# A change to a kernel

A Trainium2 kernel in raw Bass. Each change is traced through the code before it is run; then its result is given, and at the end why.

## The inputs

From the reference program:

~~~python
D_MODEL = 1024
BATCH = 1
SEQ = 1024
DEPTH = 1
CHUNK = 64
HEAD_DIM = 64
N_BRANCH = 4
BRANCH_WIDTH = D_MODEL // N_BRANCH
CONV_WIDTH = 3
SC_WIDTH = BRANCH_WIDTH
SB_HEADS = BRANCH_WIDTH // HEAD_DIM
SB_WIDTH = SB_HEADS * HEAD_DIM
SB_BLOCK = 128
RW_HEADS = BRANCH_WIDTH // HEAD_DIM
RW_WIDTH = RW_HEADS * HEAD_DIM
RW_DECAY_LORA = 64
RW_A_LORA = 64
RW_GATE_LORA = 128
RW_GN_EPS = 64e-5
RW_DECAY_SCALE = math.exp(-0.5)
SG_GROUPS = 4
SG_WIDTH = BRANCH_WIDTH
SG_GROUP_WIDTH = SG_WIDTH // SG_GROUPS
SG_CHUNK = 128
D_FF = ((8 * D_MODEL // 3 + 127) // 128) * 128
RMS_EPS = 1e-6
LN_EPS = 1e-5
SC_OFF = 0
SB_OFF = SC_OFF + 3 * SC_WIDTH
RW_OFF = SB_OFF + 3 * SB_WIDTH
RW_COLS = 3 * RW_WIDTH + RW_DECAY_LORA + RW_A_LORA + RW_GATE_LORA
SG_OFF = RW_OFF + RW_COLS
GATE_OFF = SG_OFF + 2 * SG_WIDTH
IN_COLS = GATE_OFF + N_BRANCH * D_MODEL
D_MIX = D_MODEL
A_HEAD_DIM = 64
A_HEADS = (D_MIX // 2) // A_HEAD_DIM
A_WIDTH = A_HEADS * A_HEAD_DIM
BLOCK = 128
B_HEADS = 8
def setup_inputs(seed=0):
    out = dict(first_inputs(seed))
    for name, value in second_inputs(seed + 1).items():
        if name != "x":
            out[name + "_2"] = value
    return out
def setup_inputs(seed=0):
    import zlib
    import numpy as np
    out = dict(_drawn_inputs(seed))
    spreads = {}
    factors = {'gate_b': 3.707,
     'rw_w2': 4.082,
     'rw_a0': 7.69,
     'rw_k_k': 8.0,
     'rw_k_a': 6.841,
     'rw_gn_g': 7.526,
     'rw_gn_b': 8.0,
     'sg_ln_g': 8.0,
     'sg_ln_b': 8.0,
     'sg_b': 6.434,
     'ffn_norm_g': 2.807,
     'rel_bias_2': 8.0,
     'norm_gain_2': 6.438,
     'a_q_gain_2': 8.0,
     'a_k_gain_2': 8.0,
     'q_c_gain_2': 8.0,
     'kv_c_gain_2': 8.0,
     'qn_gain_2': 8.0,
     'qr_gain_2': 8.0,
     'kn_gain_2': 8.0,
     'kr_gain_2': 8.0}
    for name, (base, spread) in spreads.items():
        noise = np.random.default_rng([zlib.crc32(name.encode()), seed]).standard_normal(out[name].shape)
        drawn = base * np.exp(spread * noise) if base else spread * noise
        out[name] = jnp.asarray(drawn.astype(out[name].dtype))
    for name, factor in factors.items():
        out[name] = (out[name] * factor).astype(out[name].dtype)
    return out
~~~

## The kernel

This version passes the check below. Parts that the changes do not touch are left out, as marked.

~~~python
import itertools
import math
from contextlib import ExitStack
import numpy as np
import concourse.bass as bass
from concourse import mybir
P = 128
T = 1024
D = 1024
KT = D // P
HALF = 512
NB = T // P
BW = 256
BT = BW // P
C = 64
# ... lines 16 to 117 left out
SEMS = (
    "w_split", "prm_clear", "prm_in", "rel_in", "par_in", "h_ready", "x_out", "gate_ready",
    "y_split", "p_ready", "bias_rows", "bias_out", "at_s", "q_split", "kv_split", "pos_in",
    "at_pt_copied0", "at_pt_copied1", "out_taken", "consts", "wsg_copied", "wsg_ready", "masks", "rk_m", "rk_p", "rk_lv",
# ... lines 122 to 129 left out
    "g_split", "h_split", "bias_p", "n2_sq", "n2_ss", "n2_q", "at_z", "at_o_taken", "at_o",
    "at_p", "at_pt", "at_root", "at_half_gated", "rot", "sines",
# ... lines 132 to 148 left out
def hybrid_layers(nc, x, mix_norm_g, w_in, gate_b, sc_conv_w, sc_out, sb_out, rw_mu, rw_w0, rw_w2,
# ... lines 150 to 158 left out
    with ExitStack() as ctx:
# ... lines 160 to 269 left out
        gated = [at(f"gated{z}", [P, T], F32, H0 + o * K) for z, o in enumerate((52, 32))]
# ... lines 271 to 341 left out
        gp = ctx.enter_context(nc.psum_tensor("gp", [P, 2, T], F32))
# ... lines 343 to 410 left out
            return (sum_0, sum_1, sum_2)[e][:, :]
        def x_scale(e):
            return (up_scale, in_scale, fin_scale)[e][:, :]
        def slot(p):
            if P_FFN <= p < P_IN2 and p % 4 >= 2:
                return sm[:, 2 * (p % 2):2 * (p % 2) + 2, :].rearrange("p a b -> p (a b)")
            if P_BR <= p < P_BR + EARLY:
                return sm[:, 2:4, :].rearrange("p a b -> p (a b)")
            return gp[:, p % 2, :]
        def gate_place(d, n):
            return gate_first if n == 0 and d < 2 else gate_in[n]
        def state_place(ch):
            u = ch // 2 % 4
            return sm[:, ch % 2, :].rearrange("p (f u c) -> p f u c", f=2, u=4)[:, :, u, :]
        def up_bank(p, i):
            return bank((0 if p % 2 else 4) + PRODUCT_BANK[i])
        def up_view(p, m):
            pair = sm[:, 2 * m:2 * m + 2, :].rearrange("p a b -> p (a b)")
            return pair if p % 2 else gp[:, m, :]
        def w_slot(n):
            r = n % WRING
            if r >= 4:
                return [w[:, :] for w in w_more[r - 4]]
            c = slice(HALF * (r % 2), HALF * (r % 2) + HALF)
            return w_hi[:, r // 2, c], w_lo[:, r // 2, c]
        def w_quad(n):
            p, i = divmod(n, 7)
            raw = up_raw[p % 2]
            return (raw[:, 0, 0:HALF], w_sum[0][:, :], w_sum[1][:, :], raw[:, 1, 0:HALF], raw[:, 0, HALF:1024],
                    raw[:, 1, HALF:1024], w_sum[1][:, :])[i]
        def down_tiles(c):
            return 4 if c < 5 else 2
        def slot_frees(p):
            return frees_before(p - 2 if P_FFN + 2 <= p < P_IN2 else p)
        def bank(b):
            if b < 4:
                return sm[:, b, :]
            return gp[:, (b - 4) // 2, HALF * (b % 2):HALF * (b % 2) + HALF]
        PAIRS = 2 * NB
        def sb_chunks(m):
            before = sum(n // 4 + 1 for n in range(m))
            return [(c, before + c) for c in range(m // 4 + 1)]
        def sb_blocks(m, c):
            return [2 * k + hh for k in range(2 * c, min(2 * c + 2, m // 2 + 1)) for hh in range(2)]
        def sb_pieces(step):
            starts = [(m, step - SB_START[m]) for m in range(PAIRS)]
            turns = [(m, step - SB_START[m + 1]) for m in range(PAIRS)]
            return ([(m, c - 1) for m, c in turns if 1 <= c <= m // 4 + 1],
                    [(m, c) for m, c in turns if 0 <= c <= m // 4],
                    [(m, c) for m, c in starts if 0 <= c <= m // 8])
        def sb_scores_through(m, c):
            return sum(2 * (n // 8 + 1) for n in range(m)) + 2 * (c + 1)
        def at_unit(u):
            return u // 8 % 4, BLOCK_ORDER[u % 8]
        def at_place(u):
            return u % 4 if u < UNITS else (0, 3, 2, 1)[u % 4]
        def at_chunks(u):
            before = sum(BLOCK_ORDER[n] // 2 + 1 for n in range(u % 8))
            first = PAIR_CHUNKS * (u // 8) + before
            return [(c, first + c) for c in range(at_unit(u)[1] // 2 + 1)]
        def at_blocks(u, c):
            return [2 * k + hh for k in range(2 * c, min(2 * c + 2, at_unit(u)[1] + 1)) for hh in range(2)]
        def in_tile(n):
            return (c_q[:, n, :] if n < 2 else c_kv[:, :] if n == 2 else k_rope[:, :] if n == 3
# ... lines 475 to 483 stand in the diff
            return small[:, c:c + 2] if hh is None else small[:, c + hh:c + hh + 1]
        @block.sync
        def _(sp):
            wait = Waits(sp, None)
            def load_weights(t):
                if t >= 2:
                    sp.wait_ge(s["w_split"], t - 1)
                for dst, src in weight_dmas(t):
                    sp.dma_start(dst, src).then_inc(s[f"w_loaded{t % 2}"], 16)
            sp.dma_start(mix_row[:, :], mix_norm_g[0].rearrange("(t p) -> t p", p=P)).then_inc(s["x_in0"], 16)
            for tt in range(NB):
                sp.dma_start(x_tok[:, tt, :], x[0, P * tt:P * tt + P, :]).then_inc(x_landed(tt), 16)
            load_weights(0)
            wait("prm_clear")
            rows = [("gate_b", gate_b[0]), ("sc_w", sc_conv_w[0]),
                    ("mu", rw_mu[0]), ("w0", rw_w0[0]), ("a0", rw_a0[0]), ("k_k", rw_k_k[0]),
                    ("k_a", rw_k_a[0]), ("r_k", rw_r_k[0]), ("gn_g", rw_gn_g[0]), ("gn_b", rw_gn_b[0]), ("ffn_g", ffn_norm_g[0]),
                    ("fin_g", final_norm_g), ("g2", norm_gain_2[0]), ("q_c", q_c_gain_2[0]),
                    ("kv_c", kv_c_gain_2[0])]
            for name, a in rows:
                if name == "sc_w":
                    src = a.rearrange("w (t p) -> (w t) p", p=P)
                elif name == "r_k":
                    src = a.rearrange("(t h) p -> t (h p)", h=2)
                else:
                    src = a.rearrange("(t p) -> t p", p=P)
                r = ROWS[name]
                sp.dma_start(prm[r:r + src.shape[0], 0, :], src).then_inc(s["prm_in"], 16)
            for name, a in (("a_q", a_q_gain_2[0]), ("a_k", a_k_gain_2[0]), ("qn", qn_gain_2[0]), ("kn", kn_gain_2[0]),
                            ("qr", qr_gain_2[0]), ("kr", kr_gain_2[0])):
                r, n = ROWS[name], P // a.shape[0]
                sp.dma_start(prm[r:r + 1, 0, :].rearrange("o (n p) -> o n p", n=n),
                             a.rearrange("(o n p) -> o n p", o=1, n=1).to_broadcast([1, n, P // n])) \
                    .then_inc(s["prm_in"], 16)
            sp.dma_start(rel_rows[0:32, :], rel_bias_2).then_inc(s["rel_in"], 16)
            sp.dma_start(buckets[:, :], bucket_table).then_inc(s["rel_in"], 16)
            sp.dma_start(freq[:, :], rope_freq).then_inc(s["par_in"], 16)
            taps = ffn_conv_w[0].rearrange("w (t p) -> (w t) p", p=P)
            sp.dma_start(prm[:, 1, :], taps[0:P]).then_inc(s["prm_in"], 16)
            sp.dma_start(prm[0:4, 2, :], taps[P:P + 4]).then_inc(s["prm_in"], 16)
            for n, a in enumerate((sg_ln_g[0], sg_ln_b[0])):
                sp.dma_start(row_g[:, n, :], a.partition_broadcast(P)).then_inc(s["par_in"], 16)
            sp.dma_start(lora[0:64, 0, :], rw_w2[0]).then_inc(s["par_in"], 16)
            sp.dma_start(lora[64:128, 0, :], rw_a2[0]).then_inc(s["par_in"], 16)
            sp.dma_start(lora[:, 1, :], rw_g2[0]).then_inc(s["par_in"], 16)
            sp.dma_start(sg_bias[:, :], sg_b[0]).then_inc(s["par_in"], 16)
            sp.dma_start(sg_w_raw[:, :, :], sg_w[0].rearrange("g t s -> t g s")).then_inc(s["par_in"], 16)
            load_weights(1)
            wait("x_turned", 2 * NB)
            sp.dma_start(x_spill, x_t[:, :, :]).then_inc(s["x_out"], 16)
            for t in range(2, T_GATE + 2):
                load_weights(t)
                if t == 4:
                    wait("bias_rows")
                    sp.dma_start(bias_spill, bias_vec[:, :]).then_inc(s["bias_out"], 16)
            for g in range(32):
                load_weights(T_GATE + 2 + g)
                sp.wait_ge(s["gate_ready"], g + 1)
                sp.dma_start(gates_spill[g], gate_out[:, g % 2, :]).then_inc(s[f"gate_stored{g % 2}"], 16)
            for t in range(T_RW + 2, T_BR + 2):
                load_weights(t)
            for z in range(2):
                sp.wait_ge(s[f"gate_stored{z}"], 16 * 16)
            def load_gate(d, n):
                if d:
# ... lines 549 to 682 left out
        def _(pool):
# ... lines 684 to 755 left out
            for g in range(32):
                split_weights(T_GATE + 1 + g)
                for step in (2 * g, 2 * g + 1):
                    for m, c in sb_pieces(step)[2]:
# ... lines 760 to 771 left out
            def rk_levels(ft):
                pool.wait_ge(s["rk_m"], ft + 1)
                for n in range(1, 6):
# ... lines 775 to 783 left out
                    pool.tensor_tensor(m_lv[n % 2][:, :, :, :].rearrange("p h u c -> p (h u) c"),
                                       m_t[:, :, :, :].rearrange("p h u c -> p (h u) c"),
                                       masks[:, 3 + n, :].unsqueeze(1).to_broadcast([P, NCH, C]),
# ... lines 787 to 789 left out
            for ft in range(2):
                ends = small[:, 32 + 16 * ft:48 + 16 * ft].rearrange("p (u q) -> p q u", q=2)
                for q in range(2):
                    ins = pool.tensor_tensor(s_step[ft][:, q], masks[:, 0, :].unsqueeze(1).to_broadcast([P, NB, C]),
                                             ends[:, q].unsqueeze(2).to_broadcast([P, NB, C]), ALU.mult)
# ... lines 795 to 800 left out
            for q, (d, n) in enumerate(MERGE_ORDER):
# ... lines 802 to 816 left out
                pool.tensor_tensor(merged[:, d % 2, :], merged[:, d % 2, :], gated[q % 2][:, :], ALU.add) \
# ... lines 818 to 824 left out
            turn = rope_turn[:, :].rearrange("p (b h c) -> p b h c", b=4, h=2)
            select(turn[:, :, 1, :], [[-32, 4], [-1, 16]], 0, 1, ALU.not_equal, 1.0)
            select(turn[:, :, 0, :], [[-32, 4], [-1, 16]], -16, 1, ALU.not_equal, -1.0)
# ... lines 828 to 895 left out
            for j in range(4):
                pool.wait_ge(s["at_o_taken"], UNITS + NB * (j + 1))
# ... lines 898 to 902 left out
        def _(pe):
# ... lines 904 to 948 left out
            for i in range(2 * NB):
# ... lines 950 to 954 left out
                for k in range(4):
                    mm = pe.transpose(bank(4 + i % 4)[:, P * k:P * k + P],
# ... lines 957 to 1063 left out
            for g in range(32):
# ... lines 1065 to 1067 left out
                for half in range(2):
# ... lines 1069 to 1072 left out
                    outputs, turns, scores = sb_pieces(2 * g + half)
# ... lines 1074 to 1077 left out
                    for m, c in scores:
# ... lines 1079 to 1121 left out
            def rk_products(ft, o, lhs, rhs):
                for u in range(NB):
                    for q in range(2):
                        for hh in range(2):
                            c = slice(P * u + C * q, P * u + C * q + C)
                            mm = pe.matmul(bank(o + hh)[part(q), C * u:C * u + C], lhs[part(hh), c], rhs[part(hh), c],
# ... lines 1128 to 1147 left out
            def rk_turn(n):
# ... lines 1149 to 1155 left out
                for tt in range(NB):
                    mm = pe.transpose(gp[:, 1, P * tt:P * tt + P], src[:, P * tt:P * tt + P], ident[:, :])
                mm.then_inc(s["rk_tok_t"], 1)
            def rk_post(kind, ft, z):
                for u in range(NB):
                    for hh in range(2):
                        for q in range(2):
                            tokens = gp[part(q), z, HALF * hh + C * u:HALF * hh + C * u + C]
                            states = gp[part(hh), z, HALF * q + C * u:HALF * q + C * u + C]
                            o, l, r = {
# ... lines 1166 to 1168 left out
                                "step": (states, xa[ft][part(q), hh, u, :], b_tok[ft][part(q), u, part(hh)]),
# ... lines 1170 to 1173 left out
            def rk_post_0(place):
# ... lines 1175 to 1183 left out
                elif place == 3:
                    pe.wait_ge(s["rk_post0"], 2)
                    rk_post("step", 0, 1)
# ... lines 1187 to 1193 left out
            def rk_rounds(ft, beside):
                pe.wait_ge(s["rk_mats_taken"], 5 * ft + 3)
                for n in range(1, 6):
                    z = 5 * ft + n - 1
                    pe.wait_ge(s["rk_lv"], z + 1)
                    for hh in range(2):
                        if n > 1:
                            pe.wait_ge(s["rk_x_added"], 2 * z - 1 + hh)
                        for u in range(NB):
                            for q in range(2):
                                mm = pe.matmul(bank(hh)[part(q), C * u:C * u + C], m_lv[n % 2][part(q), hh, u, :],
# ... lines 1205 to 1207 left out
                    for hh in range(2):
# ... lines 1209 to 1211 left out
                        for u in range(NB):
                            c = slice(C * u, C * u + C)
                            if n < 5:
                                for q in range(2):
                                    pe.matmul(bank(2 + hh)[part(q), c], inv_t[ft][part(q), hh, u, :],
                                              m_p[part(q), hh, u, :], start=True, stop=True, skip_group_check=True)
                            for q in range(2):
                                mm = pe.matmul(bank(4 + hh)[part(q), c], m_p[part(q), hh, u, :],
# ... lines 1220 to 1244 left out
            def rk_local(ch):
# ... lines 1246 to 1257 left out
                for ft in range(2):
                    for hh in range(2):
                        o = gp[part(hh), ft, HALF * q + C * u:HALF * q + C * u + C]
# ... lines 1261 to 1284 left out
            rk_post("step", 1, 1)
# ... lines 1286 to 1291 left out
            for ch in range(1, NCH):
# ... lines 1293 to 1302 left out
                for ft in range(2):
                    for hh in range(2):
                        mm = pe.matmul(gp[part(hh), ft, HALF * q + C * u:HALF * q + C * u + C], s_all[part(hh), ch, ft, :],
# ... lines 1306 to 1377 left out
                        hi, lo = g_tile[c % 2][k]
                        for half in range(2):
                            cols = slice(HALF * half, HALF * half + HALF)
                            o = slot(p)[:, cols]
                            pe.matmul(o, wh, hi[:, cols], start=(k == 0), stop=False)
                            pe.matmul(o, wh, lo[:, cols], start=False, stop=False)
                            mm = pe.matmul(o, wl, hi[:, cols], start=False, stop=(k == n - 1))
                    mm.then_inc(s["p_ready"], 1)
            def turn_rope(view, place):
                for half in range(2):
                    c = slice(HALF * half, HALF * half + HALF)
                    mm = pe.matmul(sm[:, place + half, :], rope_turn[:, :], view[:, c], start=True, stop=True)
                mm.then_inc(s["rot"], 1)
            wait("quads")
            for n in range(24):
                if n == 0:
                    follow(T_IN2, P_IN2, h_hi, h_lo, "h_split", 1)
                    for z in range(2):
                        pe.wait_ge(s[f"p_free{z}"], frees_before(P_IN2 + z))
                    x_sums(1)
                else:
                    whole(T_IN2 + n, P_IN2 + n, h_hi, h_lo)
                if n == 5:
                    x_sums(2)
                i = n - 1
                if 0 <= i < 12:
                    pe.wait_ge(s["n2_sq"], i + 1)
                    if i >= 2:
                        pe.wait_ge(s["n2_rt"], i - 1)
                    which = ones if i < 3 else quad_ones if i == 3 else head_ones
                    for half in range(2):
                        mm = pe.matmul(sm[:, half, :], which[:, :], nsq[:, HALF * half:HALF * half + HALF],
                                       start=(i != 1), stop=(i != 0), skip_group_check=True)
                    mm.then_inc(s["n2_ss"], 1)
                elif 12 <= i < 16:
                    p = P_IN2 + i
                    pe.wait_ge(s[f"p_free{p % 2}"], frees_before(p) + 1)
                    if i == 12:
                        pe.wait_ge(s["root"], 3)
                    else:
                        pe.wait_ge(s["v_taken"], 8 + i - 12)
                    for tt in range(NB):
                        mm = pe.transpose(sm[:, 2 + tt // 4, P * (tt % 4):P * (tt % 4) + P],
                                          vt_2[:, i - 12, P * tt:P * tt + P], ident[:, :])
                    mm.then_inc(s["v_turned"], 1)
                elif i == 16:
                    pe.wait_ge(s["n2_rt"], 11)
                    pe.wait_ge(s["n2_q"], 3)
                    turn_rope(k_rope, 0)
            pe.wait_ge(s["v_taken"], 12)
            pe.wait_ge(s["rot_used"], 1)
            pe.wait_ge(s["n2_q"], 11)
            def attention(units, scores, s_buf, pt_buf, v, evicted):
                def z(u):
                    if u >= 1:
                        pe.wait_ge(s["at_s"], 2 * u)
                    scores(*at_unit(u))
                def turn(u):
                    pe.wait_ge(s["at_p"], 2 * (u + 1))
                    for c, r in at_chunks(u):
                        if r >= 3:
                            pe.wait_ge(s[f"at_pt_copied{(r - 3) % 2}"], (r - 3) // 2 + 1)
                        for n, b in enumerate(at_blocks(u, c)):
                            k, hh = divmod(b, 2)
                            mm = pe.transpose(bank(4 + r % 3)[:, P * n:P * n + P],
                                              s_buf[:, at_place(u), hh, P * k:P * k + P], ident[:, :])
                        mm.then_inc(s["at_pt"], 1)
                def output(u):
                    if u >= 1:
                        pe.wait_ge(s["at_o_taken"], u)
# ... lines 1448 to 1460 stand in the diff
                for u in units[0:3]:
                    z(u)
# ... lines 1463 to 1471 stand in the diff
            def scores_a(j, qb):
                w = P * (qb + 1)
                for a in range(0, w, HALF):
                    m = min(HALF, w - a)
                    for hh in range(2):
                        rows = slice(C * hh, C * hh + C)
                        mm = pe.matmul(sm[:, 2 * hh + a // HALF, 0:m], q_2[rows, j, T - P * qb - P:T - P * qb],
                                       k_2[rows, j, a:a + m], start=True, stop=True)
                        if a + m == w:
                            mm.then_inc(s["at_z"], 1)
            attention(range(UNITS), scores_a, att_s, att_pt, v_2, P_LATENT)
            pe.wait_ge(s["kv_split"], 1)
            pe.wait_ge(s["w_split"], T_UKV + 1)
            def latent(n):
                kind, j = LATENT[n]
                p = P_LATENT + n
                if kind == "r":
                    pe.wait_ge(s["w_split"], T_UQ + 1)
                    pe.wait_ge(s["q_split"], 2)
                elif kind == "q" and j:
                    pe.wait_ge(s["w_split"], T_UQ + 2)
                pe.wait_ge(s[f"p_free{p % 2}"], frees_before(p))
                if kind == "t":
                    pe.wait_ge(s["n2_q"], 11 + 5 + j)
                    for half in range(2):
                        c = slice(HALF * half, HALF * half + HALF)
                        mm = pe.matmul(gp[:, p % 2, c], rope_turn[:, :], q_rope[j][:, c], start=True, stop=True)
                elif kind == "k":
                    mm = product(p, [ring(T_UKV, P * j, P * j + P)], P, ckv_hi, ckv_lo)
                elif kind == "v":
                    wh, wl = ring(T_UKV, HALF, 2 * HALF)
                    for half in range(2):
                        o, c = gp[:, p % 2, HALF * half:HALF * half + HALF], slice(P * (2 * j + half), P * (2 * j + half) + P)
                        pe.matmul(o, ckv_hi[:, 0, c], wh, start=True, stop=False)
                        pe.matmul(o, ckv_lo[:, 0, c], wh, start=False, stop=False)
                        mm = pe.matmul(o, ckv_hi[:, 0, c], wl, start=False, stop=True)
                else:
                    t, c = (T_UQ, P * j) if kind == "r" else (T_UQ, 256) if j == 0 else (T_UQ + 1, P * (j - 1))
                    mm = product(p, [ring(t, 384 * k + c, 384 * k + c + P) for k in range(2)], P, cq_hi, cq_lo)
                mm.then_inc(s["p_ready"], 1)
            def head_sums(i):
                kind = NORMED[i][1]
                pe.wait_ge(s["hn_sq"], i + 1)
                if i >= 2:
                    pe.wait_ge(s["hn_rt"], i - 1)
                for half in range(2):
                    mm = pe.matmul(sm[:, 2 * (i % 2) + half, :], (quad_ones if kind == "r" else head_ones)[:, :],
                                   hsq[:, i % 2, HALF * half:HALF * half + HALF], start=True, stop=True)
                mm.then_inc(s["hn_ss"], 1)
            done = 0
            for n in range(len(LATENT) + 1):
                if n < len(LATENT):
                    latent(n)
                if done < len(NORMED) and NORMED[done][0] < n - (NORMED[done][1] == "k"):
                    head_sums(done)
                    done += 1
            pe.wait_ge(s["hn_rt"], len(NORMED))
            pe.wait_ge(s["n2_q"], 11 + 8)
            pe.wait_ge(s["rope_in0"], past["rope_in0"] + 32)
            def scores_b(j, qb):
                if j >= 2:
                    pe.wait_ge(s["rope_in1"], past["rope_in1"] + 32)
                w = P * (qb + 1)
                q = slice(P * qb, P * qb + P)
# ... lines 1536 to 1586 left out
        def _(act):
# ... lines 1588 to 1618 left out
            for t in range(T_GATE):
# ... lines 1620 to 1623 left out
                ps = gp[:, t % 2, :]
# ... lines 1625 to 1643 left out
            def gate(g):
# ... lines 1645 to 1647 left out
                act.activation(gate_out[:, g % 2, :], gp[:, g % 2, :], ACT.Sigmoid, bias=pcol("gate_b", g)) \
# ... lines 1649 to 1662 left out
            for step in range(64):
                if step % 2:
                    gate(step // 2)
                outputs, turns, scores = sb_pieces(step)
# ... lines 1667 to 1675 left out
                for m, c in scores:
                    sb_sigmoids(m, c)
            def rk_block(i):
                j = RW_ORDER[i]
                act.wait_ge(s["p_ready"], P_RW + i + 1)
                act.activation(zr[:, j, :], gp[:, i % 2, :], ACT.Copy, scale=small[:, 64 + j:65 + j]) \
# ... lines 1682 to 1724 left out
            def tokens_0(n):
                act.wait_ge(s["rk_tok_t"], n + 1)
                ft, kind = divmod(n, 4)
                act.copy((a_tok, b_tok, k_tok, v_tok)[kind][ft][:, :, :],
                         gp[:, 1, :].rearrange("p (u c) -> p u c", u=NB)).then_inc(s["rk_tok0"], 1)
            def post_0(n, dst, z):
                act.wait_ge(s["rk_post"], n)
                act.copy(dst[:, :, :, :].rearrange("p h u c -> p (h u c)"), gp[:, z, :]).then_inc(s["rk_post0"], 1)
            for z in range(10):
                for hh in range(2):
                    act.wait_ge(s["rk_p"], 2 * z + hh + 1)
                    act.copy(m_p[:, hh], bank(hh).rearrange("p (u c) -> p u c", u=NB)).then_inc(s["rk_m_p"], 1)
# ... lines 1737 to 1751 left out
            for ft in range(2):
                act.copy(y_sb[ft].rearrange("p (u q c) -> p q u c", q=2, c=C),
                         gp[:, ft, :].rearrange("p (q u c) -> p q u c", q=2, c=C)).then_inc(s["rk_y_sb"], 1)
# ... lines 1755 to 1910 left out
            for n in range(24):
# ... lines 1912 to 1917 left out
                if n >= 16:
                    act.wait_ge(s["scaled"], 2 * FT + n - 15)
                    dst = z_a[:, n - 16, :] if n < 20 else z_b[:, n - 20, :]
                    act.activation(dst, gp[:, p % 2, :], ACT.Silu).then_inc(s[f"p_free{p % 2}"], 1)
# ... lines 1922 to 1938 left out
            def attention(units, s_buf, pt_buf):
                def exps(u, hh):
                    w = P * (at_unit(u)[1] + 1)
                    act.wait_ge(s["at_s"], 2 * u + hh + 1)
                    act.activation(s_buf[:, at_place(u), hh, 0:w], s_buf[:, at_place(u), hh, 0:w], ACT.Exp, scale=-1.0,
                                   bias=at_small(0, u, hh), accum_out=at_small(1, u, hh)).then_inc(s["at_p"], 1)
                for u in units[0:2]:
                    for hh in range(2):
                        exps(u, hh)
                for u in units:
                    mine = [(c, r) for c, r in at_chunks(u) if r % 2 == 0]
                    for n in range(2):
                        for c, r in (mine[0:1], mine[1:])[n]:
                            b = at_blocks(u, c)
                            act.wait_ge(s["at_pt"], r + 1)
                            act.copy(pt_buf[:, u % 2, b[0]:b[0] + len(b), :],
                                     bank(4 + r % 3)[:, 0:P * len(b)].rearrange("p (b q) -> p b q", q=P)) \
                                .then_inc(s["at_pt_copied0"], 1)
                        if u + 2 in units:
# ... lines 1958 to 1970 left out
            for n in range(len(LATENT) + 1):
                p = P_LATENT + n
                if n < len(LATENT) and LATENT[n][0] in "vr":
                    kind, j = LATENT[n]
                    act.wait_ge(s["p_ready"], p + 1)
                    if kind == "v":
                        act.copy(v_b[:, 2 * j:2 * j + 2, :], gp[:, p % 2, :].rearrange("p (n c) -> p n c", n=2)) \
                            .then_inc(s[f"p_free{p % 2}"], 1)
                    else:
                        act.copy(raw_tile(kind, j), gp[:, p % 2, :]).then_inc(s[f"p_free{p % 2}"], 1)
# ... lines 1981 to 2002 left out
        def _(dve):
# ... lines 2004 to 2010 left out
            for i in range(2 * NB):
                n, g = divmod(i, 2)
                wait("x_t")
                dve.tensor_copy(x_t[:, 4 * g:4 * g + 4, P * n:P * n + P],
                                bank(4 + i % 4).rearrange("p (k c) -> p k c", k=4)).then_inc(s["x_turned"], 1)
# ... lines 2016 to 2067 left out
            wait.after(dve.tensor_tensor(v_sg[:, :, :], v_sg[:, :, :],
                                         row_g[:, 0, :].unsqueeze(1).to_broadcast([P, NB, BW]), ALU.mult))
            dve.tensor_tensor(v_sg[:, :, :], v_sg[:, :, :],
                              row_g[:, 1, :].unsqueeze(1).to_broadcast([P, NB, BW]), ALU.add) \
# ... lines 2072 to 2077 left out
            def gate_mixed(b):
# ... lines 2079 to 2082 left out
                wait.after(dve.tensor_tensor(mixed, mixed, sg_bias_t[:, ft, :].unsqueeze(1).to_broadcast([P, 4, P]),
# ... lines 2084 to 2087 left out
            for n in range(2):
# ... lines 2089 to 2093 left out
                dve.tensor_tensor(cx, gp[:, t % 2, :], sc_c[:, n, :], ALU.mult).then_inc(s[f"p_free{t % 2}"], 1)
# ... lines 2095 to 2114 left out
            def rk_shift(i):
                j, done = RW_ORDER[i], f"p_free{i % 2}"
                dve.wait_ge(s["rk_z"], i + 1)
                dve.scalar_tensor_tensor(zr[:, j, 1:T], gp[:, i % 2, 0:T - 1], pcol("mu", j), zr[:, j, 1:T],
# ... lines 2119 to 2122 left out
            def ends(ft):
                return decay_end(ft).unsqueeze(2).to_broadcast([P, NCH, C])
            def chunks(x):
# ... lines 2126 to 2139 left out
            def prep_keys(ft):
# ... lines 2141 to 2156 left out
                wait.after(dve.tensor_tensor(chunks(f), chunks(zk), ends(ft), ALU.mult))
            def prep_ends(ft):
# ... lines 2159 to 2163 left out
                wait.after(dve.tensor_tensor(chunks(rk_e[ft][:, :]), chunks(rk_b[ft][:, :]), ends(ft), ALU.mult))
# ... lines 2165 to 2183 left out
            def mask(n):
                return masks[:, n, :].unsqueeze(1).to_broadcast([P, NCH, C])
            def four(b):
                v = sm[:, b:b + 2, :].rearrange("p a b -> p (a b)") if b < 4 else gp[:, (b - 4) // 2, :]
                return chunks(v)
# ... lines 2189 to 2202 left out
            def eight(b):
                return bank(b).rearrange("p (u c) -> p u c", u=NB)
# ... lines 2205 to 2219 left out
            def tokens_1(n):
# ... lines 2221 to 2224 left out
                dve.tensor_copy((a_tok, b_tok, k_tok, v_tok)[kind][ft][:, :, :],
                                gp[:, 1, :].rearrange("p (u c) -> p u c", u=NB)).then_inc(s["rk_tok1"], 1)
            def post_xa(ft, n):
                dve.wait_ge(s["rk_post"], n)
                dve.tensor_copy(flat(xa[ft]), chunks(gp[:, 1, :])).then_inc(s["rk_post1"], 1)
            def post_step(ft, n):
                dve.wait_ge(s["rk_diag"], ft + 1)
                dve.wait_ge(s["rk_post"], n)
                dve.tensor_tensor(flat(s_step[ft]), flat(s_step[ft]), chunks(gp[:, 1, :]), ALU.add) \
                    .then_inc(s["rk_post1"], 1)
            def post_q(ft, n, z):
                dve.wait_ge(s["rk_post"], n)
                zq = zr[:, ft, :].rearrange("p (u q c) -> p q u c", q=2, c=C)
                dve.tensor_tensor(zq, zq, gp[:, z, :].rearrange("p (q u c) -> p q u c", q=2, c=C), ALU.add) \
# ... lines 2239 to 2259 left out
            def gate_product(q):
# ... lines 2261 to 2266 left out
                o = merged[:, d % 2, :] if n == 0 else gated[q % 2][:, :]
# ... lines 2268 to 2334 left out
            for d in range(KT):
# ... lines 2336 to 2338 left out
                dve.tensor_tensor(x_mid[:, d, :], gp[:, p % 2, :], x_back[:, d % 2, :], ALU.add) \
# ... lines 2340 to 2462 left out
                wait("rope_mid")
                dve.tensor_tensor(view, view, tmp, ALU.add).then_inc(s["rot_used"], 1)
            dve.wait_ge(s["root"], 2)
            for n in range(24):
                p = P_IN2 + n
                dve.wait_ge(s["p_ready"], p + 1)
                ps = gp[:, p % 2, :]
                if n < 16:
                    dst = in_tile(n)[:, ::-1] if 4 <= n < 8 else in_tile(n)
                    dve.tensor_tensor(dst, ps, in_scale[:, :], ALU.mult).then_inc(s[f"p_free{p % 2}"], 1)
                else:
                    dve.tensor_tensor(ps, ps, in_scale[:, :], ALU.mult).then_inc(s["scaled"], 1)
                if 2 <= n < 13:
                    n2_normed(n - 1)
                if n == 2:
                    wait("pos_in", 16)
                    wait.after(dve.tensor_copy(ang[:, :], pos_i[:, :]))
                    wait.after(dve.tensor_scalar(ang[:, :], ang[:, :], freq[:, :], None, ALU.mult))
                elif n == 3:
                    wait.after(dve.tensor_scalar(turns[:, :], ang[:, :], 1.0 / (2 * math.pi), ROUND, ALU.mult, ALU.add))
                    wait.after(dve.tensor_scalar(turns[:, :], turns[:, :], -ROUND, None, ALU.add))
                elif n == 4:
                    for part in TURN:
                        wait.after(dve.scalar_tensor_tensor(ang[:, :], turns[:, :], -part, ang[:, :],
                                                            ALU.mult, ALU.add))
                elif 6 <= n < 10:
                    dve.wait_ge(s["root"], 3)
                    for k in range(2 * n - 12, 2 * n - 10):
                        dve.scalar_tensor_tensor(x_mid[:, k, :], x_mid[:, k, :], pcol("fin_g", k), fin_scale[:, :],
                                                 ALU.mult, ALU.mult).then_inc(s["x_normed"], 1)
                elif n == 10:
                    dve.wait_ge(s["x_normed"], KT)
                    wait.after(dve.tensor_scalar(sin_t[:, :], ang[:, :], -PI_IN, PI_IN, ALU.max, ALU.min))
                    wait.after(dve.tensor_scalar(ang[:, :], ang[:, :], math.pi / 2, None, ALU.add))
                elif n == 11:
                    wait.after(dve.tensor_scalar(turns[:, :], ang[:, :], math.pi, -2 * math.pi, ALU.is_gt, ALU.mult))
                    wait.after(dve.tensor_tensor(ang[:, :], ang[:, :], turns[:, :], ALU.add))
                    wait.after(dve.tensor_scalar(cos_t[:, :], ang[:, :], -PI_IN, PI_IN, ALU.max, ALU.min))
                    dve.tensor_copy(small[:, 80:81], ones[:, 0:1]).then_inc(s["angles"], 1)
                elif 13 <= n < 17:
                    if n == 13:
                        dve.wait_ge(s["x_out"], 32)
                    wait("v_turned")
                    dve.tensor_copy(v_2[:, :, P * (n - 13):P * (n - 12)],
                                    sm[:, 2:4, :].rearrange("p a (n c) -> p (a n) c", c=P)).then_inc(s["v_taken"], 1)
                elif n == 17:
                    dve.wait_ge(s["sines"], 2)
                    dve.wait_ge(s["n2_q"], 3)
                    add_rope(k_rope[:, :], 0, k_tmp[:, :])
            def attention(units, table_of, s_buf, pt_buf, gate, step, beside=lambda u: None):
                def scores(u, hh):
                    w = P * (at_unit(u)[1] + 1)
                    dve.wait_ge(s["at_z"], 2 * u + hh + 1)
                    tab = table_of(u, hh)
                    a = 0 if u < UNITS else HALF - w // 2
                    dve.tensor_tensor_reduce(
                        out=s_buf[:, at_place(u), hh, 0:w],
                        in0=sm[:, 2 * hh:2 * hh + 2, :].rearrange("p a b -> p (a b)")[:, a:a + w],
                        in1=tab[:, T - w:T], scale=1.0, scalar=3e38, op0=ALU.add, op1=ALU.min,
                        accum_out=at_small(0, u, hh)).then_inc(s["at_s"], 1)
                def roots(u):
                    dve.wait_ge(s["at_p"], 2 * (u + 1))
                    dve.reciprocal(at_small(2, u), at_small(1, u)).then_inc(s["at_root"], 1)
                for u in units[0:3]:
# ... lines 2527 to 2554 stand in the diff
                    dve.wait_ge(s[f"table_in{j % 3}"], 32 * (j // 3 + 1))
                return table[:, (j - 1) % 2, hh, :] if j else table_0[:, hh, :]
            def latent_low(u):
                if u == 0:
                    dve.wait_ge(s["c_high"], 1)
                    dve.tensor_tensor(ckv_lo[:, 0, :], c_kv[:, :], ckv_hi[:, 0, :].bitcast(F32), ALU.subtract) \
                        .then_inc(s["kv_split"], 1)
            attention(range(UNITS), bias_table, att_s, att_pt, z_a, -1, latent_low)
            def c_low(k):
                dve.wait_ge(s["c_high"], k + 2)
                dve.tensor_tensor(cq_lo[:, k, :], c_q[:, k, :], cq_hi[:, k, :].bitcast(F32), ALU.subtract) \
                    .then_inc(s["q_split"], 1)
            def head_normed(i):
                n, kind, j = NORMED[i]
                raw = raw_tile(kind, j)
                dve.wait_ge(s["hn_rt"], i + 1)
                if kind == "r":
                    dve.scalar_tensor_tensor(raw, raw, q_scaled[:, 1:2], hrt[:, i % 2, :],
                                             ALU.mult, ALU.mult).then_inc(s["n2_q"], 1)
                    return
                gain = pcol("kn") if kind == "k" else q_scaled[:, 0:1]
                dve.scalar_tensor_tensor(raw, raw, gain, hrt[:, i % 2, :], ALU.mult, ALU.mult).then_inc(s["n2_q"], 1)
            def q_roped(j):
                wait("rope_mid")
                dve.tensor_tensor(q_rope[j][:, :], q_rope[j][:, :], rope_tmp[:, :], ALU.add).then_inc(s["rot_used"], 1)
            def cos_part(j):
                dve.tensor_tensor(q_rope[j][:, :], q_rope[j][:, :], cos_t[:, :], ALU.mult).then_inc(s["rope_mid"], 1)
            at = {n: i for i, (n, _, _) in enumerate(NORMED)}
            for n in range(len(LATENT)):
                if n < len(LATENT):
                    kind, j = LATENT[n]
                    p = P_LATENT + n
                    done = s[f"p_free{p % 2}"]
                    if kind in "kqt":
                        dve.wait_ge(s["p_ready"], p + 1)
                    if n in (2, 4):
                        c_low(n // 2 - 1)
                    if kind == "t":
                        if j:
                            dve.wait_ge(s["rot_used"], 2)
                        dve.tensor_tensor(rope_tmp[:, :], gp[:, p % 2, :], sin_t[:, :], ALU.mult).then_inc(done, 1)
                        if j == 0:
                            cos_part(0)
                    elif kind in "kq":
                        dve.tensor_copy(raw_tile(kind, j), gp[:, p % 2, :]).then_inc(done, 1)
                if n - 2 in at and n < 15:
                    head_normed(at[n - 2])
                if n == 13:
                    q_roped(0)
            for z in range(2):
                dve.wait_ge(s[f"p_free{z}"], frees_before(P_OUT))
            wait("causal")
            def late_heads(u):
                if u == UNITS:
                    head_normed(8)
                    cos_part(1)
                    q_roped(1)
                elif u == UNITS + 1:
                    head_normed(9)
                else:
                    dve.wait_ge(s["n2_q"], 11 + len(NORMED))
            attention(range(UNITS, 2 * UNITS), lambda u, hh: causal, att_s, att_pt, z_b, 1, late_heads)
            for d in range(KT):
                p = P_OUT + d
                dve.wait_ge(s["p_ready"], p + 1)
# ... lines 2620 to 2622 left out
                if d < KT - 1:
                    dve.tensor_tensor(x_out[:, d % 2, :], gp[:, p % 2, :], x_back2[:, d % 2, :], ALU.add) \
                        .then_inc(s[f"p_free{p % 2}"], 1)
                    continue
                for half in range(2):
                    c = slice(HALF * half, HALF * half + HALF)
                    dve.wait_ge(s["p_ready"], p + 1 + half)
                    dve.tensor_tensor(x_out[:, d % 2, c], gp[:, p % 2, c], x_back2[:, d % 2, c], ALU.add) \
# ... lines 2631 to 2665 left out
~~~

## The check

Each version is built for the chip and then run in the instruction-level simulator with its race detector on. The run must end, and the outputs must be finite and agree with the reference within bounds. A version can fail by a data race, a semaphore race, a deadlock, NaN or inf, wrong values, a read of memory that it has not written, or a refusal by the build. The simulator fills memory that was never written with NaN and refuses most reads of bytes that still belong to an earlier tile.

## Change 1, to the kernel above

~~~diff
--- before.py
+++ after.py
@@ -475,9 +475,9 @@
                     else q_2[:, n - 4, :] if n < 8 else k_2[:, n - 8, :] if n < 12 else vt_2[:, n - 12, :])
         def raw_tile(kind, j):
             return (k_tile[:, j, 0, :] if kind == "k" else q_rope[j][:, :] if kind == "r" else q_tile[j][:, :])
-        def at_o_place():
+        def at_o_place(u):
             return gp[:, 1, HALF:HALF + P]
-        def at_share_place():
+        def at_share_place(u):
             return gp[:, 1, HALF + P:HALF + 2 * P]
         def at_small(kind, u, hh=None):
             c = 96 + 8 * kind + 2 * (u % 4)
@@ -1448,13 +1448,13 @@
                     j, qb = at_unit(u)
                     pe.wait_ge(s["at_root"], u + 1)
                     for hh in range(2):
-                        pe.matmul(at_share_place()[C * hh:C * hh + C, :], at_small(2, u, hh).to_broadcast([P, C]),
+                        pe.matmul(at_share_place(u)[C * hh:C * hh + C, :], at_small(2, u, hh).to_broadcast([P, C]),
                                   ident[:, :], start=True, stop=True, skip_group_check=True)
                     for c, r in at_chunks(u):
                         pe.wait_ge(s[f"at_pt_copied{r % 2}"], r // 2 + 1)
                         for b in at_blocks(u, c):
                             k, hh = divmod(b, 2)
-                            mm = pe.matmul(at_o_place()[C * hh:C * hh + C, :],
+                            mm = pe.matmul(at_o_place(u)[C * hh:C * hh + C, :],
                                            v[:, k, C * (2 * j + hh):C * (2 * j + hh) + C], pt_buf[:, u % 2, b, :],
                                            start=(k == 0), stop=(k == qb), skip_group_check=True)
                     mm.then_inc(s["at_o"], 1)
@@ -1463,9 +1463,9 @@
                 for parity in range(2):
                     pe.wait_ge(s[f"p_free{parity}"], frees_before(evicted))
                 for u in units:
-                    turn(u)
                     if u + 3 in units:
                         z(u + 3)
+                    turn(u)
                     output(u)
                 pe.wait_ge(s["at_s"], 2 * (units[-1] + 1))
                 pe.wait_ge(s["at_o_taken"], units[-1] + 1)
@@ -2527,28 +2527,34 @@
                     for hh in range(2):
                         scores(u, hh)
                     beside(u)
-                for u in units[0:2]:
-                    roots(u)
-                for u in units:
-                    for c, r in at_chunks(u):
-                        if r % 2:
-                            b = at_blocks(u, c)
-                            dve.wait_ge(s["at_pt"], r + 1)
-                            dve.tensor_copy(pt_buf[:, u % 2, b[0]:b[0] + len(b), :],
-                                            bank(4 + r % 3)[:, 0:P * len(b)].rearrange("p (b q) -> p b q", q=P)) \
-                                .then_inc(s["at_pt_copied1"], 1)
-                    if u + 3 in units:
-                        scores(u + 3, 0)
-                    if u + 2 in units:
-                        roots(u + 2)
-                    if u + 3 in units:
-                        scores(u + 3, 1)
+                def gated(u):
                     dve.wait_ge(s["at_o"], u + 1)
                     j, qb = at_unit(u)
                     z = gate[:, j, P * qb:P * qb + P]
-                    dve.tensor_tensor(z, z, at_o_place()[:, ::step], ALU.mult).then_inc(s["at_half_gated"], 1)
+                    dve.tensor_tensor(z, z, at_o_place(u)[:, ::step], ALU.mult).then_inc(s["at_half_gated"], 1)
                     dve.wait_ge(s["at_half_gated"], u + 1)
-                    dve.tensor_tensor(z, z, at_share_place()[:, ::step], ALU.mult).then_inc(s["at_o_taken"], 1)
+                    dve.tensor_tensor(z, z, at_share_place(u)[:, ::step], ALU.mult).then_inc(s["at_o_taken"], 1)
+                def copied(u, chunks):
+                    for c, r in chunks:
+                        b = at_blocks(u, c)
+                        dve.wait_ge(s["at_pt"], r + 1)
+                        dve.tensor_copy(pt_buf[:, u % 2, b[0]:b[0] + len(b), :],
+                                        bank(4 + r % 3)[:, 0:P * len(b)].rearrange("p (b q) -> p b q", q=P)) \
+                            .then_inc(s["at_pt_copied1"], 1)
+                roots(units[0])
+                for u in units:
+                    mine = [(c, r) for c, r in at_chunks(u) if r % 2]
+                    if u + 1 in units:
+                        roots(u + 1)
+                    if u > units[0]:
+                        gated(u - 1)
+                    if u + 3 in units:
+                        scores(u + 3, 0)
+                    copied(u, mine[0:1])
+                    if u + 3 in units:
+                        scores(u + 3, 1)
+                    copied(u, mine[1:])
+                gated(units[-1])
             def bias_table(u, hh):
                 j = at_unit(u)[0]
                 if u % 8 == 0 and hh == 0:
~~~

### Trace

1. The diff, in order. Hunk 1: `at_o_place` and `at_share_place` gain an argument `u` but return the same slices of `gp[:, 1, HALF:...]`, bank 7. Hunk 2: `output(u)` passes `u`. Hunk 3: on TensorE `z(u + 3)` moves ahead of `turn(u)`; it touches `sm` banks 0-3 and `at_z`, `at_s`. Hunk 4: VectorE's loop is reordered. `roots(u + 1)` replaces `roots(u + 2)`, `gated(u - 1)` is delayed by one trip, and `scores(u + 3, 0)` precedes the first odd chunk copy, with `scores(u + 3, 1)` between the copies. It touches `at_small`, `s_buf`, `pt_buf`, `at_root`, `at_s`, `at_pt_copied1`, `at_half_gated` and `at_o_taken`.

2. Names and calls. All four call sites of the two place functions pass `u`. `def gated(u)` is local to VectorE's `attention`, so the outer list `gated`, used by `gate_product` and the pool code, is not rebound. In `copied`, the parameter `chunks` hides the outer helper only there. The operands are those of the removed lines, with unchanged shapes, engines and memories.

3. Does TensorE's earlier `z` stall? `z(u)` waits `at_s >= 2 * u`. First trip, u=0: `z(3)` needs 6, and the prologue scores of units 0, 1, 2 give 6. u=1: `z(4)` needs 8; VectorE's trip 0 makes increments 7 and 8. Those need `at_z` 7 and 8, from `z(3)`, already issued. Between them stands `copied(0, mine[0:1])`, which waits for nothing: unit 0 has one chunk, r = 0, and VectorE copies only odd ones.

4. VectorE trip 0 from the top: `roots(0)` needs `at_p >= 2` and `roots(1)` needs 4. ScalarE makes four increments in `for u in units[0:2]` from prologue scores. `output(0)` then needs `at_root >= 1` and the copies of unit 0. No cycle.

5. A middle trip, u=10. TensorE: `z(13)` needs `at_s >= 26`, reached at the end of `scores(12, 1)` in VectorE trip 9. `turn(10)` needs `at_p >= 22`; ScalarE runs `exps(10, 1)` in its trip 8. `output(10)` needs `at_o_taken >= 10`, which `gated(9)` gives in VectorE trip 10, and `at_root >= 11`, which `roots(10)` gives in trip 9. VectorE trip 10: `roots(11)` needs `at_p >= 24`, from ScalarE's trip 9, which needs only `turn(9)` and scores of unit 11. `gated(9)` needs `at_o >= 10`, from `output(9)`, which precedes `z(13)`. `scores(13, 0)` needs `at_z >= 27` from `z(13)`. All of these precede their waiters.

6. Can a unit with four chunks lock? Chunk r+3 in `turn` waits for chunk r: `pe.wait_ge(s[f"at_pt_copied{(r - 3) % 2}"], (r - 3) // 2 + 1)`. If r is odd, its copy is VectorE's `mine[0:1]`, which waits before it only on `scores(u + 3, 0)`. Had `z(u + 3)` stayed after `turn(u)`, that would be a cycle; with hunk 3 the scores are already issued. If r is even, ScalarE copies it as its own first chunk. Its next action, `exps(u + 2, 0)`, appears to come from the branch `if u + 2 in units`, part of which is left out; unit u+2's scores finish in VectorE trip u-1. The four-chunk unit gets through.

7. Last trips. In u=29, 30, 31 no `z` or `scores` is issued. `output(31)` needs `at_o_taken >= 31`: `gated(30)` runs at the top of trip 31, ahead of the copies. `gated(units[-1])` follows and gives 32, meeting the closing TensorE wait. `roots(31)` is issued in trip 30. Each unit gets one `roots`, one `gated` and every odd chunk, so all counters keep their totals for the second call.

8. Is `s_buf` overwritten too early? Within a call, `scores(u + 3)` writes the place of unit u-1, read by the transposes of `turn(u - 1)`. Formerly the copies of unit u stood ahead too; `gated(u - 1)` still does, with `dve.wait_ge(s["at_o"], u + 1)` taken at u-1, that is `at_o >= u`. The increment sits on the last matmul of `output(u - 1)`, after `turn(u - 1)`; the TensorE page has matmuls complete in program order. ScalarE's `exps(u - 1)` are covered by the `at_p` wait in `roots`. In the first trip of call one, place 3 has no earlier attention user. In call two, unit 35 takes place 1, last held by unit 29, finished before `gated(31)`.

9. Could place 3 or 1 alias another tensor at that time? The layout is left out. What was lost ahead of `scores(3, 0)` is only the completion of `turn(0)`, which `z(3)` used to follow; `at_z >= 7` still follows TensorE's `p_free` waits, which stand before the loop, and `at_p >= 4` still holds. No printed reader lies in the gap.

10. `at_small`, four slots. `scores(u + 3)` writes kind 0 of unit u-1, whose `exps` are done. `exps(u + 2)` writes kind 1 of unit u-2's slot: it waits for scores of u+2, issued after `roots(u)`. Is that completion of `roots(u - 2)`? Yes: `gated(u - 2)`, in that same trip u-1, waited for `output(u - 2)`, which waited on `at_root >= u - 1`. `roots(u + 1)` writes kind 2 of unit u-3's slot, read by `output(u - 3)`; `gated(u - 2)` in the trip before waited `at_o >= u - 1`.

11. PSUM. The PSUM page wants engines kept apart by bank and quadrant. `z(u + 3)` rewrites banks 0-3 only after `at_s >= 2(u+3)`, so every prior score read is complete. `turn` uses banks 4, 5, 6 and waits for chunk r-3. Bank 7 is written by `output(u)` after `at_o_taken >= u`, the second multiply of `gated(u - 1)`. While `gated(u - 1)` reads bank 7, TensorE may write banks 0-3 or 4-6. Disjoint.

12. `pt_buf[:, u % 2]` is written after `at_pt >= r + 1` of unit u, whose transposes follow `output(u - 2)` in TensorE order. Inside `gated`, the read of `z` after its write keeps `dve.wait_ge(s["at_half_gated"], u + 1)`, as the VectorE page's stale-read warning demands.

13. Side waiters. `bias_table` waits on `table_in`; its issuing conditions on SP are left out. Ahead of `scores(u + 3, 0)` VectorE still has `gated(u - 1)` and all scores through u+2, so only a dependence on unit u's copies would lock. `scores_b` waits `rope_in1` at `z(48)`, now before `turn(45)`; the SP condition is likewise unseen. Pool waits `at_o_taken` counts, which are still reached.

14. Weighing. Both queues advance in matched order, and each reused place has a completion wait. The riskiest access is the write of `s_buf` by `scores(u + 3, 0)` before unit u's copies, closed by `dve.wait_ge(s["at_o"], u + 1)` in `gated(u - 1)`. What remains is unseen aliasing or SP waits. The forecast is a pass.

Verdict before the run: it passes the check (chance of passing: 88 in 100).

### Result

The version passed the check.

## Why change 1 passed

A near version failed with a data race:

~~~text
PsumBankConflict: PSUM bank conflict (core 0): DVE READ(gp) and the earlier PE WRITE(gp) both use PSUM bank 3, partitions 0-31, and nothing orders them: the earlier instruction is PE instruction #10156 and engine DVE is only synchronized with PE instructions through #10147.
Prior Instruction I-13794 :  PE Matmult out=[dt.float32@gp_set+1664:[[2048, 64], [1, 128]]] in=[dt.float32@att_pt_281_set+2304:[[4096, 128], [1, 128]], dt.float32@v_2_262_set+512:[[4096, 128], [1, 64]]] start_tensor_calc=False stop_tensor_calc=False tile_size=(128, 64) tile_position=(0, 0) 
[cut]
~~~

From that version to this one:

~~~diff
--- before.py
+++ after.py
@@ -477,7 +477,7 @@
             return (k_tile[:, j, 0, :] if kind == "k" else q_rope[j][:, :] if kind == "r" else q_tile[j][:, :])
         def at_o_place(u):
-            return gp[:, 1, HALF + P * (u % 2):HALF + P * (u % 2) + P]
+            return gp[:, 1, HALF:HALF + P]
         def at_share_place(u):
-            return gp[:, 1, HALF + 2 * P + P * (u % 2):HALF + 3 * P + P * (u % 2)]
+            return gp[:, 1, HALF + P:HALF + 2 * P]
         def at_small(kind, u, hh=None):
             c = 96 + 8 * kind + 2 * (u % 4)
@@ -1444,6 +1444,6 @@
                         mm.then_inc(s["at_pt"], 1)
                 def output(u):
-                    if u >= 2:
-                        pe.wait_ge(s["at_o_taken"], u - 1)
+                    if u >= 1:
+                        pe.wait_ge(s["at_o_taken"], u)
                     j, qb = at_unit(u)
                     pe.wait_ge(s["at_root"], u + 1)
@@ -2547,4 +2547,6 @@
                     if u + 1 in units:
                         roots(u + 1)
+                    if u > units[0]:
+                        gated(u - 1)
                     if u + 3 in units:
                         scores(u + 3, 0)
@@ -2553,6 +2555,4 @@
                         scores(u + 3, 1)
                     copied(u, mine[1:])
-                    if u > units[0]:
-                        gated(u - 1)
                 gated(units[-1])
             def bias_table(u, hh):
~~~

TensorE and VectorE share one PSUM bank here. `output(u)` writes it, and `gated(u - 1)` reads it through `at_o_place` and `at_share_place`, all in `gp[:, 1, HALF:...]`. The line that keeps them apart is `pe.wait_ge(s["at_o_taken"], u)`. Its last needed increment comes from the second multiply of `gated(u - 1)`, so both reads are complete before `output(u)` writes. The other direction is held by `dve.wait_ge(s["at_o"], u + 1)`.

The near version alternated the columns by `u % 2` and waited only for `u - 1`. Bytes of neighbouring units were disjoint, but the bank was the same. The message's write at `gp` element 1664 = 1024 + 512 + 128 is the odd unit's output place. The operands `att_pt` at 2304 and `v_2` at 512 give block 2, so k = 1, hh = 0, j = 0. The VectorE reader is likely the preceding even unit's `gated`; the message does not name its instruction. Its "bank 3" is the fourth bank of `gp`, and the code calls it `bank(7)`.

The deciding rule is in the PSUM page and in the message: engines must be ordered by bank and quadrant, not by address. The later position of `gated(u - 1)` in the near version sets timing; that position with the stronger wait was not run.

On a chip. No chip run of this version is shown, and a pass in the simulator leaves that open.

The trace in hindsight. The forecast was right. Step 11 decided it: bank 7 is rewritten only after `at_o_taken >= u`, and `gated(u - 1)` otherwise runs beside writes to banks 0-3 or 4-6.

Step 6 is false in "waits before it only on `scores(u + 3, 0)`": `roots(u + 1)` and, after the first unit, `gated(u - 1)` also stand ahead. Both are satisfiable, as step 5 shows, so the conclusion holds.

Step 6 rested partly on left-out ScalarE lines, step 9 on the left-out layout, step 13 on the left-out SP conditions. The pass settles these doubts for the simulator.

Step 14 ranked the `s_buf` write as riskiest. That write is also covered by `at_z` from `z(u + 3)`, issued after `turn(u - 1)`; the near run points to bank 7.

To carry over. When an output place in PSUM is split in two to let TensorE run a unit ahead of VectorE, check whether both halves lie in one bank. If they do and also share a quadrant, the wait must still cover the previous unit's last read.
